# A change to a kernel

A Trainium2 kernel in raw Bass. Each change is traced through the code before it is run; then its result is given, and at the end why.

## The inputs

From the reference program:

~~~python
D_MODEL = 2048
BATCH = 1
SEQ = 256
DEPTH = 2
GRID_W = 64
HEAD_DIM = 128
A_HEADS = 8
A_KV_HEADS = 2
B_HEADS = 4
B_Q_LORA = 512
B_KV_LORA = 256
B_NOPE = 128
B_ROPE = 64
B_V = 128
C_HEADS = 4
WIN_ROWS = 8
WIN_COLS = 16
D_MIX = A_HEADS * HEAD_DIM + B_HEADS * B_V + C_HEADS * HEAD_DIM
Q_BLOCK = 128
ROPE_THETA = 10000.0
NORM_EPS = 1e-6
IN_SPLITS = (
    A_HEADS * HEAD_DIM,
    A_KV_HEADS * HEAD_DIM,
    A_KV_HEADS * HEAD_DIM,
    A_HEADS * HEAD_DIM,
    B_Q_LORA,
    B_KV_LORA,
    B_ROPE,
    B_HEADS * B_V,
    C_HEADS * HEAD_DIM,
    C_HEADS * HEAD_DIM,
    C_HEADS * HEAD_DIM,
    C_HEADS * HEAD_DIM,
)
D_IN = sum(IN_SPLITS)
DEPTH_2 = 1
MIX_WIDTH = D_MODEL
NSA_HEAD_DIM = 64
NSA_HEADS = (MIX_WIDTH // 2) // NSA_HEAD_DIM
NSA_KV_HEADS = max(1, NSA_HEADS // 4)
NSA_GROUP = NSA_HEADS // NSA_KV_HEADS
NSA_WIDTH = NSA_HEADS * NSA_HEAD_DIM
NSA_KV_WIDTH = NSA_KV_HEADS * NSA_HEAD_DIM
CMP_LEN = 32
CMP_STRIDE = 16
CMP_HIDDEN = 128
EPS = 1e-6
def setup_inputs(seed=0):
    out = dict(first_inputs(seed))
    for name, value in second_inputs(seed + 1).items():
        if name != "x":
            out[name + "_2"] = value
    return out
def setup_inputs(seed=0):
    import zlib
    import numpy as np
    out = dict(_drawn_inputs(seed))
    spreads = {}
    factors = {'b_q_norm': 2.673,
     'b_ada_2': 7.85,
     'g_norm_mix_2': 8.0,
     'g_norm_ffn_2': 26.553,
     'g_norm_final_2': 8.058,
     'cmp_pe_k_2': 8.0,
     'cmp_pe_v_2': 43.693,
     'cmp_k_w1_2': 3.299,
     'cmp_k_w2_2': 3.147,
     'g_nsa_out_2': 64.0,
     'g_ret_out_2': 8.0,
     'peer_u_2': 2.669}
    for name, (base, spread) in spreads.items():
        noise = np.random.default_rng([zlib.crc32(name.encode()), seed]).standard_normal(out[name].shape)
        drawn = base * np.exp(spread * noise) if base else spread * noise
        out[name] = __import__('jax').numpy.asarray(drawn.astype(out[name].dtype))
    for name, factor in factors.items():
        out[name] = (out[name] * factor).astype(out[name].dtype)
    return out
~~~

## The kernel

This version passes the check below. Parts that the changes do not touch are left out, as marked.

~~~python
from contextlib import ExitStack
import numpy as np
import concourse.bass as bass
from concourse import mybir
P = 128
F32 = mybir.dt.float32
F32R = mybir.dt.float32r
BF16 = mybir.dt.bfloat16
U32 = mybir.dt.uint32
ALU = mybir.AluOpType
ACT = mybir.ActivationFunctionType
AX = mybir.AxisListType.X
SEQ, DM = 256, 2048
# ... lines 14 to 16 left out
HD = 128
# ... lines 18 to 20 left out
NSA_HEADS, NSA_D = 16, 64
CMP_LEN, CMP_STRIDE = 32, 16
NCMP = (SEQ - CMP_LEN) // CMP_STRIDE + 1
RET_HEADS = 8
PEER_HEADS, KEYS, TOPK = 8, 128, 16
PAIRS = PEER_HEADS * TOPK
MODS = 6
R = 4
# ... lines 29 to 38 left out
PARTS = 4
PART = KEYS // PARTS
PART_G = PART // R
# ... lines 42 to 46 left out
BATCH = 8
assert SEQ // BATCH == PART
ADA_CG = MODS * DM // 512
ADA_H = KD // 2
ADA_TM, ADA_FM, ADA_WO = 3, 2, 2
ADA_LAYER = ADA_TM + ADA_FM + ADA_WO
ADA_TM2, ADA_FM2, ADA_WO2 = 3, 5, 2
A_TM2 = LAYERS * ADA_LAYER
A_FM2 = A_TM2 + ADA_TM2
A_WO2 = A_FM2 + ADA_FM2
assert A_WO2 + ADA_WO2 == ADA_CG
ADA_UNIT = DM // 2
ADA_UNITS = ADA_CG * ADA_H
MOD_CUTS = (0, 4 * A_TM2, 4 * A_WO2, 4 * ADA_CG)
A_Q, A_K, A_V, B_CQ, C_V, B_CKV, B_KR, TM_W = 0, 1024, 1280, 1536, 2048, 2560, 2816, 3072
QK_HEADS = 10
GATE_CHUNKS = 16
C_Q, C_K, FM_C = 16, 20, 24
V_S, V_W, V_R, TM2_W = 0, 256, 512, 1536
NQ, KC, VC, KS, KW, RQ, RK, RG, FM2_C = 0, 8, 10, 12, 14, 16, 24, 32, 40
NGATE = 3 * NSA_HEADS
SMALL = {}
_at = 0
for _name, _n in (("ident", P), ("one", 1), ("pow", 32), ("g_pre", 4 * KD), ("b_qn", 2 * 4), ("b_kvn", 2 * 2),
                  ("b_ada", MODS * KD), ("iota", P)):
    SMALL[_name] = (_at, _n)
    _at += _n
SMALL_W = _at
CONST1 = {}
_at = 0
for _name, _n in (("cos", T * 128), ("sin", T * 128), ("cos_b", T * 64), ("sin_b", T * 64),
                  ("g_qk", LAYERS * 2 * 128), ("nbr", SEQ)):
    CONST1[_name] = (_at, _n)
    _at += _n
CONST1_W = _at
CONST2 = {}
_at = 0
for _name, _n in (("dist", 3 * P), ("cmp_bias", NSA_HEADS * T * NCMP), ("w_gate", KD * NGATE), ("row_ok", T),
                  ("w2k", P), ("w2v", NSA_D), ("pe", 2 * CMP_LEN), ("g_nsa", 8), ("g_ret", 8)):
    CONST2[_name] = (_at, _n)
    _at += _n
CONST2_W = _at
DECAY_W = RET_HEADS * 3 * P
SLOPES = np.exp2(-8.0 * (np.arange(NSA_HEADS, dtype=np.float32) + 1.0) / NSA_HEADS).astype(np.float32)
def nsa_chunk(h):
    g, r = h // 4, h % 4
    return (g // 2) * 4 + r, g % 2
class Steps:
    def __init__(self, eng, sem):
        self.eng, self.sem, self.base, self.n = eng, sem, 0, 0
    def region(self, base):
        self.base, self.n = base, 0
    def __call__(self, ins):
        ins.then_inc(self.sem, 1)
        self.n += 1
    def done(self):
        self.eng.wait_ge(self.sem, self.base + self.n)
DVE_STEPS, POOL_STEPS = 52, 7
HH = 4480
WH = HH + 2 * KD * SEQ
WL = WH + 2 * UNIT
ACTS = WL + 2 * UNIT
GATE_PARTS = 3
TOKEN_COLS = 128
def block(nc, stream, ada, cond, small, const1, const2, decays, keys, nbr_bias, g_post, g_final, x, out):
    ctx = ExitStack()
    def sb(name, shape, dt=F32):
        return ctx.enter_context(nc.sbuf_tensor(name, shape, dt))
    def sem(name):
        return ctx.enter_context(nc.semaphore(name))
    with ctx:
        X = sb("X", [P, T, DM])
        ring = sb("ring", [P, R, UNIT])
        aring = sb("aring", [P, 2, ADA_UNIT])
        SM = sb("SM", [P, SMALL_W])
        mod = sb("mod", [P, MODS * KD])
        mod_parts = sb("mod_parts", [P, ADA_UNITS])
        gsc = sb("gsc", [P, 2, KD])
        stat = sb("stat", [P, 384])
        with ExitStack() as before_experts:
            BIG = before_experts.enter_context(nc.sbuf_tensor("BIG", [P, 2 * PART * SEQ + ACTS], F32))
        pairs = []
# ... lines 129 to 141 stand in the diff
        wh, wl = sb("wh", [P, 2, UNIT], F32R), sb("wl", [P, 2, UNIT], F32R)
        act_e = [sb("act0", [P, PART, SEQ]), sb("act1", [P, PART, SEQ])]
        ps = ctx.enter_context(nc.psum_tensor("ps", [P, 8, 512], F32))
        def area(at, *dims, buf=BIG):
            n = int(np.prod(dims))
            v = buf[:, at:at + n]
            if len(dims) == 1:
                return v
            names = "abcd"[:len(dims)]
            spec = "p (" + " ".join(names) + ") -> p " + " ".join(names)
            return v.rearrange(spec, **dict(zip(names, dims)))
        def small_of(name, *dims):
            at, n = SMALL[name]
            return area(at, *(dims or (n,)), buf=SM)
        ident, one, power = small_of("ident"), small_of("one"), small_of("pow")
        g_pre = small_of("g_pre", 4, KD)
        g_cq, g_ckv = small_of("b_qn", 2, 4), small_of("b_kvn", 2, 2)
        Xn = area(ACTS, T, DM)
        hT = area(ACTS + 6144, KD, SEQ)
        Y = area(ACTS, T, DM)
        crow = area(256, 2, ADA_UNIT)
        PT = area(ACTS, T, TM_W)
        PF = area(ACTS + 6144, FM_C, SEQ)
        OT = PF[:, 0:KD, :]
        ROT, C1 = ACTS + 12288, ACTS + 14848
        rot1, rot2 = area(ROT, QK_HEADS, HD), area(ROT + 1280, QK_HEADS, HD)
        junk = [area(ROT + 1280, 512), area(ROT, 512)]
        krot = area(0, 2, T, 64)
        qkT = area(WH, QK_HEADS, SEQ)
        cqT, ckvT = area(WH + 2560, 4, SEQ), area(WH + 3584, 2, SEQ)
        qnT, qpT = area(WL, 4, SEQ), area(WL + 1024, 4, SEQ)
        knT, kpT = area(WL + 2048, 4, SEQ), area(WL + 3072, SEQ)
        prob, probT = area(HH, 4, T, SEQ), area(HH + 2048, 4, T, SEQ)
        nbias = area(HH + 4096, 4, T, SEQ)
        vB = area(HH + 6144, T, 512)
        qpe, qpe2 = area(HH + 7168, T, 4, 64), area(HH + 7680, T, 4, 64)
        gpost = area(ACTS + 6144 + KD * SEQ, DM)
        lsquares = area(ROT, T, 512)
        def c1(name, *dims):
            at, n = CONST1[name]
            return area(C1 + at, *(dims or (n,)))
        PT2 = area(ACTS, T, TM2_W)
        PF2 = area(ACTS + 3072, FM2_C, SEQ)
        C2 = ACTS + 13312
        KCZ = C2 + CONST2_W
        kcz = area(KCZ, 4, 16)
        hid = area(KCZ + 64, 2, 64)
        vcmp = area(KCZ + 192, 4, NSA_D)
        cprob = area(KCZ + 448, T * NSA_HEADS, NCMP)
        OT2 = [PF2[:, NQ:NQ + 8, :], PF2[:, RG:RG + 8, :]]
        decay3 = [area(256 + DM, 4, 3 * P), area(WL + 1536, 4, 3 * P)]
        cprobT = area(HH, T * NSA_HEADS, P)
        nprob = [area(HH, 4, 3 * P), area(HH + 1536, 4, 3 * P)]
        ntmp = area(HH + 3072, T, 4, NSA_D)
        cmp_in = [area(HH + 4096, 4, CMP_LEN, NCMP), area(HH + 6016, 4, CMP_LEN, NCMP)]
        yret = area(HH + 4096, T * RET_HEADS, HD)
# ... lines 198 to 201 left out
        def c2(name, *dims):
            at, n = CONST2[name]
            return area(C2 + at, *(dims or (n,)))
        flat = [act_e[i][:, :, :].rearrange("p a b -> p (a b)") for i in range(2)]
        table = area(2 * SEQ * 2, 2304)
        side = aring[:, :, :].rearrange("p a b -> p (a b)")
        qP = area(0, 16, SEQ, buf=flat[0])
        score = area(0, T, 16, KEYS, buf=flat[1])
        cand = area(4096, PEER_HEADS, TOPK, TOPK, buf=flat[1])
        match = area(6144, PEER_HEADS, TOPK, TOPK, buf=flat[1])
        half_v = area(0, 16, TOPK, buf=table)
        half_i = area(256, 16, TOPK, buf=table).bitcast(U32)
        half_f = area(512, 16, TOPK, buf=table)
        top_v = area(768, PEER_HEADS, TOPK, buf=table)
        pick = area(896, PEER_HEADS, TOPK, buf=table).bitcast(U32)
        pick_i = area(1024, PEER_HEADS, TOPK, buf=table).bitcast(U32)
        pick_j = area(1152, PEER_HEADS, TOPK, buf=table).bitcast(U32)
        pick_fi = area(1280, PEER_HEADS, TOPK, buf=table)
        pick_fj = area(1408, PEER_HEADS, TOPK, buf=table)
        route = area(1536, 3, T, PAIRS, buf=table)
        gsum = [area(76, PART, BATCH, buf=stat), area(0, PART, BATCH, buf=spare)]
        gate_left = area(0, SEQ, buf=spare)
        keyT = area(0, 16, KEYS, buf=side)
# ... lines 225 to 227 left out
        ysum2 = area(HH + KD * SEQ, T, DM // 2)
# ... lines 229 to 249 left out
        tm_free, fm_free = sem("tm_free"), sem("fm_free")
# ... lines 251 to 253 left out
        dve_step, pool_step = sem("dve_step"), sem("pool_step")
# ... lines 255 to 278 left out
        hi_done, lo_done = sem("hi_done"), sem("lo_done")
        hh_done, hl_done = sem("hh_done"), sem("hl_done")
        nh_done, nl_done = sem("nh_done"), sem("nl_done")
        hot_step, sum_step, hot_done, g_full, g_used = sem("hot_step"), sem("sum_step"), sem("hot_done"), sem("g_full"), sem("g_used")
# ... lines 283 to 313 left out
        def _(pe):
            mm = pe.matmul
# ... lines 316 to 321 left out
            def rows_group(g, n, pair):
                pe.wait_ge(tm_free, n + 1)
                for s in range(R):
                    split(g, s)
                    for t in range(T):
                        tok = slice(t * P, (t + 1) * P)
                        for kk in range(4):
# ... lines 329 to 331 left out
                            mm(o, hh[:, k, tok], wh[:, s % 2, w], start=first, stop=False)
                            mm(o, hh[:, k, tok], wl[:, s % 2, w], start=False, stop=False)
                            last = mm(o, hl[:, k, tok], wh[:, s % 2, w], start=False, stop=end)
                    last.then_inc(unit_done, 1)
            def up(g, c, n):
# ... lines 337 to 339 left out
                for k in range(KD):
                    w = slice(k * P, (k + 1) * P)
                    mm(o, wh[:, c % 2, w], hh[:, k, :], start=(k == 0), stop=False)
                    mm(o, wh[:, c % 2, w], hl[:, k, :], start=False, stop=False)
                    last = mm(o, wl[:, c % 2, w], hh[:, k, :], start=False, stop=(k == KD - 1))
# ... lines 345 to 358 left out
            with pe.Fori(0, LAYERS) as l:
# ... lines 360 to 370 left out
                for b in range(5):
                    for half in range(2):
                        for t in range(T):
                            at = (2 * b + half) * HD
                            last = pe.transpose(ps[:, b, half * SEQ + t * P:half * SEQ + (t + 1) * P],
                                                PT[:, t, at:at + HD], ident)
                    last.then_inc(tr_full, 1)
                for b in range(5, 8):
                    for half in range(2):
                        k = 2 * (b - 5) + half
                        at = B_CQ + k * P if k < 4 else B_CKV + (k - 4) * P
                        for t in range(T):
                            last = pe.transpose(ps[:, b, half * SEQ + t * P:half * SEQ + (t + 1) * P],
                                                PT[:, t, at:at + P], ident)
# ... lines 385 to 388 left out
                for c in range(4):
                    for k in range(4):
                        last = mm(ps[:, c // 2, (c % 2) * SEQ:(c % 2 + 1) * SEQ],
# ... lines 392 to 395 left out
                for t in range(T):
                    for k in range(4):
                        last = mm(ps[:, 4, t * 256:(t + 1) * 256], cqT[:, k, t * P:(t + 1) * P],
# ... lines 399 to 405 left out
                for c in range(4):
                    for k in range(2):
                        last = mm(ps[:, 2 + c // 2, (c % 2) * SEQ:(c % 2 + 1) * SEQ],
                                  ring[:, 2, k * 1024 + c * P:k * 1024 + (c + 1) * P], ckvT[:, k, :],
                                  start=(k == 0), stop=(k == 1))
                for t in range(T):
                    for k in range(2):
                        last = mm(ps[:, 5 + t, :], ckvT[:, k, t * P:(t + 1) * P],
# ... lines 414 to 425 left out
                def scores(i):
                    for h in range(4):
                        for t in range(T):
                            o = ps[:, h, t * SEQ:(t + 1) * SEQ]
                            q = slice(t * P, (t + 1) * P)
                            if i < 2:
                                last = mm(o, qkT[:, 4 * i + h, q], qkT[:, 8 + i, :], start=True, stop=True)
                            elif i == 2:
                                mm(o, qnT[:, h, q], knT[:, h, :], start=True, stop=False)
                                last = mm(o, qpT[0:64, h, q], kpT[0:64, :], start=False, stop=True)
                            else:
                                last = mm(o, PF[:, C_Q + h, q], PF[:, C_K + h, :], start=True, stop=True)
                    last.then_inc(s_full, 1)
                scores(0)
                for i in range(4):
# ... lines 441 to 451 left out
                    for h in range(4):
                        for kt in range(T):
# ... lines 454 to 456 left out
                            last = mm(ps[:, 4 + h // 2, (h % 2) * SEQ:(h % 2 + 1) * SEQ], v, probT[:, h, kt, :],
# ... lines 458 to 469 left out
            for t in range(T):
                for k in range(KD):
                    last = mm(ps[:, 4, t * NGATE:(t + 1) * NGATE], hT[:, k, t * P:(t + 1) * P],
# ... lines 473 to 479 left out
            for w in range(2):
                pe.wait_ge(cin_done, w + 1)
                for u in range(2):
                    unit(G_CMP, 2 * w + u)
                    for j in range(16):
                        last = mm(ps[:, 4 + 3 * w, 0:4 * NCMP], ring[:, 2 * w + u, j * P:(j + 1) * P],
# ... lines 486 to 488 left out
            mm(ps[:, 5, 0:4 * NCMP], c2("w2k"), hid[:, 0, 0:4 * NCMP], start=True, stop=True).then_inc(kc_full, 1)
            pe.wait_ge(hid_done, 2)
            for q in range(4):
                last = mm(ps[0:NCMP, 6, q * NSA_D:(q + 1) * NSA_D], hid[:, 1, q * NCMP:(q + 1) * NCMP],
# ... lines 493 to 496 left out
            for t in range(T):
                for h in range(NSA_HEADS):
                    c, half = nsa_chunk(h)
                    at = (t * NSA_HEADS + h) * NCMP
                    last = mm(ps[:, 7, at:at + NCMP], PF2[:, NQ + c, t * P:(t + 1) * P],
# ... lines 502 to 508 left out
            for j in range(T * NSA_HEADS):
                h = j % NSA_HEADS
                last = mm(ps[:, j // 8, (j % 8) * NSA_D:(j % 8 + 1) * NSA_D], cprobT[0:NCMP, j, :],
# ... lines 512 to 515 left out
            def nscores(i):
                g, br = i // 2, i % 2
                for r in range(4):
                    c, half = nsa_chunk(4 * g + r)
                    k = kz[:, br, half * 2 + g // 2, :]
                    mm(ps[:, r, 0:P], PF2[:, NQ + c, 0:P], k[:, 0:P], start=True, stop=True)
                    last = mm(ps[:, r, P:3 * P], PF2[:, NQ + c, P:SEQ], k, start=True, stop=True)
                last.then_inc(n_full, 1)
            def rscores(i):
                for r in range(4):
                    q, k = PF2[:, RQ + 4 * i + r, :], PF2[:, RK + 4 * i + r, :]
                    mm(ps[:, r, 0:SEQ], k[:, 0:P], q, start=True, stop=True)
                    last = mm(ps[:, r, SEQ:3 * P], k[:, P:SEQ], q[:, P:SEQ], start=True, stop=True)
# ... lines 529 to 532 left out
            for i in range(8):
# ... lines 534 to 541 left out
                    if i < 6:
                        nscores(i + 2)
                    else:
                        rscores(0)
                pe.wait_ge(n_pt, 2 * (i + 1))
                v = [PT2[:, kt, (V_W if br else V_S) + g * NSA_D:(V_W if br else V_S) + (g + 1) * NSA_D] for kt in range(2)]
                for r in range(4):
                    mm(ps[:, 4, r * NSA_D:(r + 1) * NSA_D], nprobT[:, r, 0:P], v[0], start=True, stop=True)
                    o = ps[:, 4, (4 + r) * NSA_D:(5 + r) * NSA_D]
                    mm(o, nprobT[:, r, P:2 * P], v[0], start=True, stop=False)
                    last = mm(o, nprobT[:, r, 2 * P:3 * P], v[1], start=False, stop=True)
                last.then_inc(n_pv, 1)
                pe.wait_ge(n_out, i + 1)
            for i in range(2):
                pe.wait_ge(r_ready, i + 1)
                if i == 0:
                    rscores(1)
                else:
                    pe.wait_ge(yret_done, 1)
                for r in range(4):
                    h = 4 * i + r
                    v = [PT2[:, st, V_R + h * HD:V_R + (h + 1) * HD] for st in range(2)]
                    o = ps[:, 4 + r // 2, (r % 2) * SEQ:(r % 2 + 1) * SEQ]
                    a = nprob[i % 2][:, r, :]
                    mm(o[:, 0:P], a[:, 0:P], v[0], start=True, stop=True)
                    mm(o[:, P:SEQ], a[:, P:SEQ], v[0], start=True, stop=False)
                    last = mm(o[:, P:SEQ], a[:, SEQ:3 * P], v[1], start=False, stop=True)
                last.then_inc(n_pv, 1)
            for kind in range(2):
                pe.wait_ge(n_normed, kind + 1)
                if kind == 0:
                    pe.wait_ge(yret_done, 2)
                for c in range(8):
                    for t in range(T):
                        src = (onsa[:, t * NSA_HEADS + 2 * c:t * NSA_HEADS + 2 * c + 2, :].rearrange("p a b -> p (a b)")
                               if kind == 0 else yret[:, t * RET_HEADS + c, :])
                        last = pe.transpose(ps[:, 4 * kind + c // 2, (c % 2) * SEQ + t * P:(c % 2) * SEQ + (t + 1) * P],
                                            src, ident)
                    if c % 2:
                        last.then_inc(ot_full, 1)
            pe.wait_ge(ot_done, 16)
            def gate_row(j, bank):
                for k in range(KD):
                    last = mm(ps[:, bank + k // 4, (k % 4) * P:(k % 4 + 1) * P],
                              mod[:, j * KD + k:j * KD + k + 1].to_broadcast([P, P]), ident, start=True, stop=True)
                return last
            pe.wait_ge(mod_done, 2)
            gate_row(2, 4).then_inc(g1_full, 1)
            operand(LAYERS + 1)
            for i in range(WO_G):
                rows_group(G_WO2 + i, N_WO2 + i, i % 2)
            prenorm(LAYERS + 1)
            def batch(n, b, bank):
# ... lines 595 to 602 stand in the diff
                b0 = (q - 1) * PART
                if q > 1:
                    pe.wait_ge(y_used, 2 * (q - 1))
                with pe.Fori(0, PART_G) as i:
                    for c in range(R):
                        if q:
                            batch(i * R + (b0 + c), c % 2, 2 * (c % 2))
                        up(i + g0, c, i * R + (n0 + c))
            def down(g, c, first, last_unit):
                split(g, c)
                for t in range(T):
                    tok = slice(t * P, (t + 1) * P)
                    passes = [(stage_h, wh), (stage_h, wl), (stage_l, wh)]
                    for j, (lhs, rhs) in enumerate(passes):
                        for d in range(4):
                            last = mm(ps[:, 4 * t + d, :], lhs[:, c % 2, tok], rhs[:, c % 2, d * 512:(d + 1) * 512],
                                      start=first and j == 0, stop=last_unit and j == 2, skip_group_check=True)
                last.then_inc(unit_done, 1)
            def down_quarter(q):
                pe.wait_ge(g_used, (q + 1) * PART)
                pe.wait_ge(fm_free, N_U + min(q + 2, PARTS) * PART + R)
                if q == PARTS - 1:
                    pe.wait_ge(y_used, 2 * PARTS)
                g0 = G_OF[f"V{q}"]
                for c in range(R):
                    down(g0, c, c == 0, False)
                with pe.Fori(g0 + 1, g0 + PART_G - 1) as g:
                    for c in range(R):
                        down(g, c, False, False)
                for c in range(R):
                    down(g0 + PART_G - 1, c, False, c == R - 1)
            def down_half_unit(g, c, p, first, last_unit):
                split(g, c)
                for i2 in range(2):
                    for t in range(T):
                        tok = slice(t * P, (t + 1) * P)
                        for j, (part, rhs) in enumerate(((0, wh), (0, wl), (1, wh))):
                            for d in range(2):
                                at = i2 * (DM // 2) + d * 512
                                last = mm(ps[:, 4 * t + 2 * p + d, :], pairs[c % 2][:, part, i2, tok], rhs[:, c % 2, at:at + 512],
                                          start=first and i2 == 0 and j == 0, stop=last_unit and i2 == 1 and j == 2,
                                          skip_group_check=True)
                last.then_inc(unit_done, 1)
            def down_halves(q):
                pe.wait_ge(g_used, (q + 1) * PART)
                pe.wait_ge(fm_free, N_U + PARTS * PART + R)
                for p in range(2):
                    g0, n0 = G_OF[HALVED] + p * PASS_G, (q + 1) * PART + p * PASS_G * R
                    if p:
                        pe.wait_ge(g_used, n0)
                        pe.wait_ge(y_used, 2 * q + 2)
                    def slots(i, first, end):
                        for c in range(R):
# ... lines 656 to 667 left out
            for t in range(T):
                for j in range(16):
                    last = mm(ps[:, 4 * t + j // 4, (j % 4) * P:(j % 4 + 1) * P], qP[:, j, t * P:(t + 1) * P],
# ... lines 671 to 689 left out
        def _(act):
# ... lines 691 to 704 left out
            def halves(src):
                return [src[:, 0:8, :], src[:, 8:16, :]]
# ... lines 707 to 720 left out
            def rows_out(dst, g, col, pair):
                act.wait_ge(unit_done, g * R + R)
                f(dst[:, :, bass.ds(col, 512)], ps[:, 2 * pair:2 * pair + 2, :], ACT.Copy).then_inc(tm_free, 1)
# ... lines 724 to 735 left out
            with act.Fori(0, LAYERS) as l:
# ... lines 737 to 782 left out
                high_operand(halves(OT))
# ... lines 784 to 796 left out
            high_operand(halves(hT))
# ... lines 798 to 848 left out
            high_operand(halves(hT))
# ... lines 850 to 853 left out
            def high_pair(g, c, chunk):
                high(g, c)
                f(pairs[c % 2][:, 0, :, :], act_e[0][:, bass.ds(chunk, 2), :], ACT.Copy).then_inc(hi_done, 1)
            def down_halves(q):
                for p in range(2):
# ... lines 859 to 862 left out
                    for c in range(R - 1):
                        high_pair(g0 + PASS_G - 1, c + 1, PART - 2 * R + 2 * (c + 1))
                    if p == 0:
                        high_pair(g0 + PASS_G, 0, 0)
                    else:
                        high(G_OF["V3"], 0)
                        act.wait_ge(g_used, PARTS * PART)
# ... lines 870 to 876 left out
            def up_quarter(q):
# ... lines 878 to 887 left out
                g, chunk = g0 + PART_G - 1, PART - R
# ... lines 889 to 897 left out
                elif q == PARTS - 1:
                    act.wait_ge(g_used, q * PART)
                    high_pair(g + 1, 0, 0)
                else:
                    high(g + 1, 0)
                    act.wait_ge(g_used, q * PART)
# ... lines 904 to 933 left out
        def _(pool):
            steps = Steps(pool, pool_step)
            pl = nc.gpsimd
            def rsqrt(parts, mean, out_ap, signal):
# ... lines 938 to 941 left out
                pl.tensor_tensor(out_ap, mean, power[:, 0:mean.shape[-1]], ALU.pow).then_inc(signal, 1)
# ... lines 943 to 953 left out
            with pool.Fori(0, LAYERS) as l:
# ... lines 955 to 967 left out
                pl.tensor_tensor(nb8, nb8, c1("nbr")[:, None, :].to_broadcast([P, 8, SEQ]), ALU.add).then_inc(bias_masked, 1)
# ... lines 969 to 1004 left out
        def _(dve):
# ... lines 1006 to 1020 left out
            def halves(src):
                return [src[:, 0:8, :], src[:, 8:16, :]]
            def low_operand(parts, use):
                for half in range(2):
                    k = slice(half * 8, half * 8 + 8)
                    dve.wait_ge(hh_done, use * 2 + (half + 1))
                    tt(hl[:, k, :], parts[half], hh[:, k, :].bitcast(F32), ALU.subtract).then_inc(hl_done, 1)
                dve.wait_ge(hl_done, use * 2 + 2)
                dve.sem_inc(dve_passed, 1)
            def low(g, c):
                dve.wait_ge(hi_done, g * R + (c + 1))
                return tt(wl[:, c % 2, :], ring[:, c, :], wh[:, c % 2, :].bitcast(F32), ALU.subtract)
            def next_low(g, c):
                low(g + (c + 1) // R, (c + 1) % R).then_inc(lo_done, 1)
            def modulation(cg, h):
# ... lines 1036 to 1038 left out
                stt(w, w, 1.0, crow[:, h % 2, :], ALU.mult, ALU.mult,
                    accum_out=mod_parts[:, bass.ds(u, 1)]).then_inc(a_used, 1)
            def take_modulation(part):
# ... lines 1042 to 1047 left out
                tt(mod[:, cols], mod[:, cols], small_of("b_ada")[:, cols], ALU.add).then_inc(mod_done, 1)
            def rotate(dst, src, tmp, cos, sin, heads, half):
                def split(a):
                    return a.rearrange("p h (a s n) -> p h a s n", a=2, s=2)
                n = cos.shape[-1]
                c3 = cos[:, None, :].to_broadcast([P, heads, n])
                s5 = sin.rearrange("p (a s n) -> p a s n", a=2, s=2)
                for s in range(2):
                    st(tt(split(tmp)[:, :, :, s, :], split(src)[:, :, :, 1 - s, :],
                          s5[:, None, :, s, :].to_broadcast([P, heads, 2, half]), ALU.mult))
# ... lines 1058 to 1069 left out
            with dve.Fori(0, LAYERS) as l:
# ... lines 1071 to 1076 left out
                for b in range(8):
                    dve.wait_ge(nh_done, l * 8 + (b + 1))
                    for k in (2 * b, 2 * b + 1):
                        ins = stt(hl[:, k, :], ps[:, b, (k % 2) * SEQ:(k % 2 + 1) * SEQ], gcol[:, k:k + 1],
                                  hh[:, k, :].bitcast(F32), ALU.mult, ALU.subtract)
# ... lines 1082 to 1099 left out
                def latents():
                    for t in range(T):
                        for at, n, j in ((B_CQ, 512, 20), (B_CKV, 256, 22)):
                            st(ts(PT[:, t, at:at + n], PT[:, t, at:at + n], rsq[:, j + t:j + t + 1], None, ALU.mult))
# ... lines 1104 to 1108 left out
                def gains(t):
                    qk = PT[:, t, 0:QK_HEADS * HD].rearrange("p (h d) -> p h d", d=HD)
                    st(tt(rot1, qk, rsq[:, 10 * t:10 * t + 10].unsqueeze(2).to_broadcast([P, QK_HEADS, HD]), ALU.mult))
                    st.done()
                    st(tt(rot1[:, 0:8], rot1[:, 0:8], g_qk[:, l, 0, :].unsqueeze(1).to_broadcast([P, 8, HD]), ALU.mult))
                    st(tt(rot1[:, 8:10], rot1[:, 8:10], g_qk[:, l, 1, :].unsqueeze(1).to_broadcast([P, 2, HD]), ALU.mult))
# ... lines 1115 to 1180 left out
                for i in range(4):
# ... lines 1182 to 1185 left out
                    tt(p8, p8, rinv[:, i % 2, :].unsqueeze(2).to_broadcast([P, 8, SEQ]), ALU.mult).then_inc(p_ready, 1)
# ... lines 1187 to 1200 left out
                low_operand(halves(OT), l)
# ... lines 1202 to 1223 left out
            low_operand(halves(hT), LAYERS)
# ... lines 1225 to 1240 left out
            for w, chunk in ((0, KC), (1, VC)):
                dve.wait_ge(zeroed, w + 2)
                for half in range(2):
                    rows = slice(half * 64, half * 64 + 64)
                    for gp in range(2):
                        for a in range(2):
                            src = PF2[rows, chunk + gp, :].rearrange("p (n b) -> p b n", b=16)[:, :, a:a + NCMP]
                            last = tt(cmp_in[w][rows, half * 2 + gp, 16 * a:16 * a + 16, :], src,
                                      pe_cols[rows, w, 16 * a:16 * a + 16].unsqueeze(2).to_broadcast([64, 16, NCMP]), ALU.add)
# ... lines 1250 to 1273 left out
            tt(cprob, cprob, cmx.unsqueeze(2).to_broadcast([P, 32, NCMP]), ALU.subtract).then_inc(cs_done, 1)
# ... lines 1275 to 1289 left out
            tt(onsa, ps[:, 0:4, :].rearrange("p b (j d) -> p (b j) d", d=NSA_D),
               cw.unsqueeze(2).to_broadcast([P, 32, NSA_D]), ALU.mult).then_inc(co_done, 1)
# ... lines 1292 to 1313 left out
            for i in range(8):
# ... lines 1315 to 1328 left out
                st(tt(ntmp.rearrange("p t r d -> p (t r) d"), ps[:, 4, :].rearrange("p (j d) -> p j d", d=NSA_D),
                      rinv[:, i % 2, :].unsqueeze(2).to_broadcast([P, 8, NSA_D]), ALU.mult))
# ... lines 1331 to 1340 left out
            tt(onsa, onsa, cw.unsqueeze(2).to_broadcast([P, 32, NSA_D]), ALU.mult).then_inc(n_normed, 1)
# ... lines 1342 to 1346 left out
            st(tt(yret, yret, crs[:, 0:16].unsqueeze(2).to_broadcast([P, 16, HD]), ALU.subtract))
# ... lines 1348 to 1354 left out
            tt(yret, yret, cw[:, 0:16].unsqueeze(2).to_broadcast([P, 16, HD]), ALU.mult).then_inc(n_normed, 1)
# ... lines 1356 to 1365 left out
                    modulation(i + A_WO2, j)
            take_modulation(2)
            dve.wait_ge(mod_done, 3)
            scales(1, 4)
            dve.wait_ge(tm_free, N_WO2 + WO_G + 2)
            dve.wait_ge(g1_full, 1)
            row = ps[:, 4:8, :].rearrange("p a b -> p (a b)")
            for t in range(T):
                st(tt(Y[:, t, :], Y[:, t, :], row, ALU.mult))
                st.done()
                tt(X[:, t, :], X[:, t, :], Y[:, t, :], ALU.add).then_inc(x_done, 1)
            dve.wait_ge(x_done, T * (LAYERS + 2))
            prenorm(LAYERS + 1, lambda k: gsc[:, 1, k:k + 1], lambda k: mod[:, 3 * KD + k:3 * KD + k + 1])
            def low_v(g, c, q):
                low(g, c)
                chunk = (g - G_OF[f"V{q}"]) * R + c
                tt(stage_l[:, c % 2, :], act_e[q % 2][:, chunk, :], stage_h[:, c % 2, :].bitcast(F32),
                   ALU.subtract).then_inc(lo_done, 1)
            dve.wait_ge(ht_done, KD * 2)
            low_operand(halves(hT), LAYERS + 2)
            with dve.Fori(G_WQ, G_WQ + WQ_G) as g:
                for c in range(R):
                    low(g + (c + 1) // R, (c + 1) % R).then_inc(lo_done, 1)
            dve.wait_ge(sc_full, 1)
            v.tensor_copy(score[:, 1].rearrange("p a b -> p (a b)"), ps[:, 4:8, :].rearrange("p a b -> p (a b)")).then_inc(sc_done, 1)
            dve.wait_ge(sc_done, 2)
            ahead_n = [0]
            def ahead():
                if ahead_n[0] < PART:
                    ahead_n[0] += 1
                    u = G_OF["U0"] * R + ahead_n[0]
                    low(u // R, u % R).then_inc(lo_done, 1)
            def top16(rows, values, indices):
                n = len(rows)
                for j in range(n):
                    st(v.max(values[j][:, 0:8], rows[j]))
                ahead()
                st.done()
                for j in range(n):
                    st(v.max_index(indices[j][:, 0:8], values[j][:, 0:8], rows[j]))
                ahead()
                st.done()
                for j in range(n):
                    st(v.match_replace(rows[j], values[j][:, 0:8], rows[j], -3.0e38))
                ahead()
                st.done()
                for j in range(n):
                    st(v.max(values[j][:, 8:16], rows[j]))
                ahead()
                st.done()
                for j in range(n):
                    st(v.max_index(indices[j][:, 8:16], values[j][:, 8:16], rows[j]))
# ... lines 1418 to 1424 stand in the diff
                st(v.tensor_copy(half_f, half_i))
                hv = half_v.rearrange("p (h s) k -> p h s k", s=2)
                st(tt(cand, hv[:, :, 0, :].unsqueeze(3).to_broadcast([P, PEER_HEADS, TOPK, TOPK]),
                      hv[:, :, 1, :].unsqueeze(2).to_broadcast([P, PEER_HEADS, TOPK, TOPK]), ALU.add))
                st.done()
                top16([cand[:, h].rearrange("p a b -> p (a b)") for h in range(PEER_HEADS)],
                      [top_v[:, h, :] for h in range(PEER_HEADS)], [pick[:, h, :] for h in range(PEER_HEADS)])
                st(ts(pick_i, pick, 4, None, ALU.logical_shift_right))
                st(ts(pick_j, pick, 15, None, ALU.bitwise_and))
                st.done()
                st(v.tensor_copy(pick_fi, pick_i))
                st(v.tensor_copy(pick_fj, pick_j))
                st.done()
                hf = half_f.rearrange("p (h s) k -> p h s k", s=2)
                for s, which in ((0, pick_fi), (1, pick_fj)):
                    shape = [P, PEER_HEADS * TOPK, TOPK]
                    m3 = match.rearrange("p h a b -> p (h a) b")
                    st(tt(m3, which.rearrange("p h k -> p (h k)").unsqueeze(2).to_broadcast(shape),
                          iota16[:, None, :].to_broadcast(shape), ALU.is_equal))
                    st.done()
                    st(tt(match, match, hf[:, :, s, :].unsqueeze(2).to_broadcast([P, PEER_HEADS, TOPK, TOPK]), ALU.mult))
                    st.done()
                    st(v.tensor_reduce(route[:, s, t, :], m3, AX, ALU.add))
                    ahead()
                    st.done()
                gates = route[:, 2, t, :].rearrange("p (h k) -> p h k", h=PEER_HEADS)
                tt(gates, top_v, top_v[:, :, 0:1].to_broadcast([P, PEER_HEADS, TOPK]), ALU.subtract).then_inc(rexp_in, 1)
            while ahead_n[0] < PART:
                ahead()
            for t in range(T):
                gates = route[:, 2, t, :].rearrange("p (h k) -> p h k", h=PEER_HEADS)
                dve.wait_ge(rexp_done, t + 1)
                st(v.tensor_reduce(hs[:, 0:8], gates, AX, ALU.add))
                st.done()
                st(v.reciprocal(hs[:, 8:16], hs[:, 0:8]))
                st.done()
# ... lines 1461 to 1486 stand in the diff
                v.tensor_reduce(gsum[b], src[:, :, :, 0:GATE_PARTS], AX, ALU.add).then_inc(sum_step, 1)
            def gated(q, n, t0, b):
                dve.wait_ge(sum_step, n + 1)
                o = act_e[q % 2][:, :, bass.ds(t0, BATCH)]
                tt(o, o, gsum[b], ALU.mult).then_inc(g_used, 1)
            def first_batch(q):
                hot_first(0, 0)
                hot_second(q, q * PART, 0, 0)
            def gate_slot(q, n, t0, c, bank=0, apart=2):
                hot_first(t0 + BATCH, (c + 1) % 2)
                hot_second(q, n + 1, t0 + BATCH, (c + 1) % 2)
                gate_sum(n, bank + apart * (c % 2), c % 2)
                gated(q, n, t0, c % 2)
            def gate_slots(q, g, i):
                for c in range(R):
                    gate_slot(q, i * R + (q * PART + c), i * R * BATCH + c * BATCH, c)
                    low(g + (c + 1) // R, (c + 1) % R).then_inc(lo_done, 1)
            def take_sum(q):
                y = ysum[q % 2]
                dve.wait_ge(g2_done, 1)
                tt(y[:, 1, :], ps[:, 4:8, :].rearrange("p a b -> p (a b)"), gate2row, ALU.mult).then_inc(y_used, 1)
            def add_sum(q):
                y = ysum[q % 2]
                dve.wait_ge(y_used, 2 * (q + 1) + 2 * (q // 3))
                st(tt(y[:, 0, :], y[:, 0, :], gate2row, ALU.mult))
                st.done()
                for t in range(T):
                    tt(X[:, t, :], X[:, t, :], y[:, t, :], ALU.add).then_inc(x_done, 1)
                dve.wait_ge(x_done, T * (LAYERS + 3 + q + q // 3))
            def low_pair(g, c, chunk):
                low(g, c)
                tt(pairs[c % 2][:, 1, :, :], act_e[0][:, bass.ds(chunk, 2), :], pairs[c % 2][:, 0, :, :].bitcast(F32),
                   ALU.subtract).then_inc(lo_done, 1)
            def take_half(p):
                dve.wait_ge(unit_done, (G_OF[HALVED] + (p + 1) * PASS_G) * R)
                tt(ysum2[:, 1, :], ps[:, 4 + 2 * p:6 + 2 * p, :].rearrange("p a b -> p (a b)"),
                   gate2row[:, p * (DM // 2):(p + 1) * (DM // 2)], ALU.mult).then_inc(y_used, 1)
            def add_half(p):
                cols = slice(p * (DM // 2), (p + 1) * (DM // 2))
                dve.wait_ge(y_used, 2 * (PARTS - 2) + 2 * (p + 1))
                st(tt(ysum2[:, 0, :], ysum2[:, 0, :], gate2row[:, cols], ALU.mult))
                st.done()
                for t in range(T):
                    tt(X[:, t, cols], X[:, t, cols], ysum2[:, t, :], ALU.add).then_inc(x_done, 1)
                dve.wait_ge(x_done, T * (LAYERS + 5 + p))
            def down_halves(q):
                for p in range(2):
                    g0, b0 = G_OF[HALVED] + p * PASS_G, p * PASS_G * R
                    n0, bank = (q + 1) * PART + b0, 2 * (1 - p)
                    if p:
                        take_half(0)
                    with dve.Fori(0, PASS_G - 1) as i:
                        for c in range(R):
                            gate_slot(q + 1, i * R + (n0 + c), i * (R * BATCH) + (b0 + c) * BATCH, c, bank, 4)
# ... lines 1541 to 1544 left out
                    for c in range(R):
                        n, t0 = n0 + i * R + c, (b0 + i * R + c) * BATCH
                        if p == 0 or c < R - 1:
                            gate_slot(q + 1, n, t0, c, bank, 4)
                        if c < R - 1:
                            low_pair(g0 + i, c + 1, PART - 2 * R + 2 * (c + 1))
                        elif p == 0:
                            low_pair(g0 + i + 1, 0, 0)
                        else:
                            gate_sum(n, bank + 4 * (c % 2), c % 2)
                            gated(q + 1, n, t0, c % 2)
                            dve.wait_ge(g_used, PARTS * PART)
                            low_v(G_OF["V3"], 0, q + 1)
            def up_quarter(q):
# ... lines 1559 to 1562 left out
                dve.wait_ge(fm_free, N_U + q * PART + R)
# ... lines 1564 to 1568 left out
                g, n, t0 = g0 + PART_G - 1, q * PART - R, SEQ - R * BATCH
                for c in range(R - 1):
                    gate_slot(q - 1, n + c, t0 + c * BATCH, c)
                    low(g, c + 1).then_inc(lo_done, 1)
                gate_sum(n + R - 1, 2 * ((R - 1) % 2), (R - 1) % 2)
                gated(q - 1, n + R - 1, t0 + (R - 1) * BATCH, (R - 1) % 2)
                dve.wait_ge(g_used, q * PART)
# ... lines 1576 to 1596 left out
            dve.wait_ge(fm_free, N_U + PARTS * PART + R)
# ... lines 1598 to 1608 left out
def rows_units(w):
    g = w.shape[1] // 512
    return w.reshape(4, 4, P, g, 512).transpose(3, 0, 2, 1, 4).reshape(4 * g, P, UNIT)
def cols_units(w):
    c = w.shape[1] // P
    return w.reshape(KD, P, c, P).transpose(2, 1, 0, 3).reshape(c, P, UNIT)
def padded(*parts):
    u = np.zeros((1, P, UNIT), np.float32)
    at = 0
    for p in parts:
        p = p.reshape(P, -1)
        u[0, :, at:at + p.shape[1]] = p
        at += p.shape[1]
    return u
def by_tile(w):
    return w.reshape(-1, P, w.shape[1]).transpose(1, 0, 2)
# ... lines 1625 to 1627 left out
def weight_stream(a):
# ... lines 1629 to 1659 left out
    u = a["peer_u_2"][0].reshape(KEYS, KEYS, KD, P).transpose(1, 3, 2, 0).reshape(KEYS, P, UNIT)
    v = a["peer_v_2"][0].reshape(KEYS, KEYS, DM).transpose(1, 0, 2)
    for name in EXPERT_ORDER:
        q = int(name[1])
        w = (u if name[0] == "U" else v)[q * PART:(q + 1) * PART]
        if name == HALVED:
            w = w.reshape(PART // 2, 2, P, 2, DM // 2).transpose(3, 0, 2, 1, 4).reshape(PART, P, UNIT)
        units.append(w)
    s = np.concatenate(units, axis=0)
    assert s.shape[0] == GROUPS * R, (s.shape, GROUPS * R)
    return s
def fill(spec, width, values):
    o = np.zeros((P, width), np.float32)
    for name, (at, n) in spec.items():
        o[:, at:at + n] = values[name]
# ... lines 1675 to 1687 left out
def host(a):
# ... lines 1689 to 1691 left out
    small = fill(SMALL, SMALL_W, {
# ... lines 1693 to 1695 left out
        "b_ada": col(b_ada), "iota": np.arange(P, dtype=np.float32)[None, :],
# ... lines 1697 to 1734 left out
    return {
        "stream": weight_stream(a), "ada": np.ascontiguousarray(ada), "cond": np.ascontiguousarray(rep(a["c_2"])), "small": small, "const1": const1,
        "const2": const2, "decays": np.ascontiguousarray(decay.astype(np.float32)),
        "keys": np.ascontiguousarray(a["peer_sub_keys_2"][0].reshape(16, KEYS, P).transpose(2, 0, 1).reshape(P, -1)),
# ... lines 1739 to 1742 left out
def kernel(**inputs):
# ... lines 1744 to 1747 left out
    args = [nc.dram_tensor(f"in_{n}", v.shape, F32, kind="ExternalInput").ap() for n, v in arrays.items()]
# ... lines 1749 to 1752 left out
~~~

## The check

Each version is built for the chip and then run in the instruction-level simulator with its race detector on. The run must end, and the outputs must be finite and agree with the reference within bounds. A version can fail by a data race, a semaphore race, a deadlock, NaN or inf, wrong values, a read of memory that it has not written, or a refusal by the build. The simulator fills memory that was never written with NaN and refuses most reads of bytes that still belong to an earlier tile.

## Change 1, to the kernel above

~~~diff
--- before.py
+++ after.py
@@ -129,13 +129,13 @@
         with ExitStack() as before_stage:
             pairs.append(before_stage.enter_context(nc.sbuf_tensor("pairs0", [P, 2, 2, SEQ], F32R)))
         stage_h, stage_l = sb("stage_h", [P, 2, SEQ], F32R), sb("stage_l", [P, 2, SEQ], F32R)
-        hot1 = sb("hot1", [P, 2, KEYS, BATCH], BF16)
-        hot2 = sb("hot2", [P, 2, GATE_PARTS, PART, BATCH], BF16)
-        equal2 = sb("equal2", [P, 2, PART, BATCH], BF16)
+        hot1 = sb("hot1", [P, 2, BATCH, KEYS], BF16)
+        hot2 = sb("hot2", [P, 2, GATE_PARTS, BATCH, PART], BF16)
+        equal2 = sb("equal2", [P, 2, BATCH, PART], BF16)
         spare = sb("spare", [P, 256])
-        iota8 = sb("iota8", [P, KEYS, BATCH], BF16)
-        gate_parts = sb("gate_parts", [P, GATE_PARTS, SEQ], BF16)
-        index = sb("index", [P, 2, SEQ], BF16)
+        iota_row = sb("iota_row", [P, KEYS], BF16)
+        gate_parts = sb("gate_parts", [P, SEQ * GATE_PARTS * 2], BF16)
+        index = sb("index", [P, 2, SEQ, 2], BF16)
         with ExitStack() as before_hh:
             pairs.append(before_hh.enter_context(nc.sbuf_tensor("pairs1", [P, 2, 2, SEQ], F32R)))
         hh, hl = sb("hh", [P, KD, SEQ], F32R), sb("hl", [P, KD, SEQ], F32R)
@@ -595,8 +595,8 @@
                 pe.wait_ge(hot_done, n + 1)
                 for j in range(BATCH):
                     at = (j % 4) * TOKEN_COLS
-                    last = mm(ps[:, bank + j // 4, at:at + GATE_PARTS * PART], hot1[:, b, :, j],
-                              hot2[:, b, :, :, j].rearrange("p a b -> p (a b)"), start=True, stop=True)
+                    last = mm(ps[:, bank + j // 4, at:at + GATE_PARTS * PART], hot1[:, b, j, :],
+                              hot2[:, b, :, j, :], start=True, stop=True)
                 last.then_inc(g_full, 1)
             def up_quarter(q):
                 g0, n0 = G_OF[f"U{q}"], N_U + q * PART
@@ -1418,7 +1418,7 @@
                 ahead()
                 st.done()
             iota16 = small_of("iota")[:, 0:TOPK]
-            st(v.tensor_copy(iota8[:, :, :], small_of("iota").unsqueeze(2).to_broadcast([P, KEYS, BATCH])))
+            st(v.tensor_copy(iota_row[:, :], small_of("iota")))
             for t in range(T):
                 top16([score[:, t, j, :] for j in range(16)], [half_v[:, j, :] for j in range(16)],
                       [half_i[:, j, :] for j in range(16)])
@@ -1461,26 +1461,39 @@
                 tt(gates, gates, hs[:, 8:16].unsqueeze(2).to_broadcast([P, PEER_HEADS, TOPK]), ALU.mult).then_inc(routed, 1)
                 dve.wait_ge(routed, t + 1)
             dve.wait_ge(rt_full, 1)
-            st(v.tensor_copy(gate_parts[:, 0, :], ps[:, 2, 0:SEQ]))
-            st(v.tensor_copy(index[:, :, :], ps[:, 0:2, 0:SEQ]))
+            gate_at = gate_parts[:, :].rearrange("p (n g t two) -> p n g t two", g=GATE_PARTS, t=BATCH, two=2)
+            def twice(row):
+                return row.rearrange("p (n t) -> p n t", t=BATCH).unsqueeze(3).to_broadcast([P, SEQ // BATCH, BATCH, 2])
+            def of_batches(row):
+                return row.rearrange("p (n t) -> p n t", t=BATCH)
+            st(v.tensor_copy(gate_at[:, :, 0, :, :], twice(ps[:, 2, 0:SEQ])))
+            st(v.tensor_copy(index[:, :, :, :], ps[:, 0:2, 0:SEQ].unsqueeze(3).to_broadcast([P, 2, SEQ, 2])))
             st.done()
-            st(tt(gate_left, ps[:, 2, 0:SEQ], gate_parts[:, 0, :], ALU.subtract))
+            st(tt(of_batches(gate_left), of_batches(ps[:, 2, 0:SEQ]), gate_at[:, :, 0, :, 0], ALU.subtract))
             st.done()
-            st(v.tensor_copy(gate_parts[:, 1, :], gate_left))
+            st(v.tensor_copy(gate_at[:, :, 1, :, :], twice(gate_left)))
             st.done()
-            st(tt(gate_parts[:, 2, :], gate_left, gate_parts[:, 1, :], ALU.subtract))
+            for two in range(2):
+                st(tt(gate_at[:, :, 2, :, two], of_batches(gate_left), gate_at[:, :, 1, :, two], ALU.subtract))
             st.done()
-            def token(table, t0, n):
-                return table[:, bass.ds(t0, BATCH)].unsqueeze(1).to_broadcast([P, n, BATCH])
+            def pairs_of(table, t0, n):
+                return table[:, bass.ds(t0, BATCH), :].unsqueeze(2).to_broadcast([P, BATCH, n // 2, 2])
+            def halves(row):
+                return row.rearrange("p t (a two) -> p t a two", two=2)
+            def counts(a, n):
+                row = iota_row[:, a:a + n].rearrange("p (a two) -> p a two", two=2)
+                return row.unsqueeze(1).to_broadcast([P, BATCH, n // 2, 2])
             def hot_first(t0, b):
-                tt(hot1[:, b, :, :], token(index[:, 0, :], t0, KEYS), iota8[:, :, :], ALU.is_equal)
+                tt(halves(hot1[:, b, :, :]), pairs_of(index[:, 0, :, :], t0, KEYS), counts(0, KEYS), ALU.is_equal)
             def hot_second(q, n, t0, b):
-                tt(equal2[:, b, :, :], token(index[:, 1, :], t0, PART), iota8[:, q * PART:(q + 1) * PART, :],
+                tt(halves(equal2[:, b, :, :]), pairs_of(index[:, 1, :, :], t0, PART), counts(q * PART, PART),
                    ALU.is_equal).then_inc(hot_step, 1)
                 dve.wait_ge(hot_step, n + 1)
-                shape = [P, GATE_PARTS, PART, BATCH]
-                tt(hot2[:, b, :, :, :], equal2[:, b, :, :].unsqueeze(1).to_broadcast(shape),
-                   gate_parts[:, :, bass.ds(t0, BATCH)].unsqueeze(2).to_broadcast(shape), ALU.mult).then_inc(hot_done, 1)
+                tt(hot2[:, b, :, :, :].rearrange("p g t (a two) -> p (g t) a two", two=2),
+                   equal2[:, b, :, :].rearrange("p t s -> p (t s)").unsqueeze(1).to_broadcast([P, GATE_PARTS, BATCH * PART]),
+                   gate_parts[:, bass.ds(t0 * (2 * GATE_PARTS), BATCH * GATE_PARTS * 2)].rearrange(
+                       "p (g two) -> p g two", two=2).unsqueeze(2).to_broadcast([P, GATE_PARTS * BATCH, PART // 2, 2]),
+                   ALU.mult).then_inc(hot_done, 1)
             def gate_sum(n, bank, b):
                 dve.wait_ge(g_full, n + 1)
                 src = ps[:, bank:bank + 2, :].rearrange("p k c -> p (k c)").rearrange("p (t s i) -> p i t s", t=BATCH, s=4)
~~~

### Trace

1. The hunks in order.
 - Hunk 1 alters allocations. `hot1`, `hot2` and `equal2` keep their sizes with batch and key axes swapped. `iota8` [KEYS, BATCH] becomes `iota_row` [KEYS], `gate_parts` grows to SEQ\*GATE_PARTS\*2, and `index` grows to [2, SEQ, 2].
 - Hunk 2 alters the matmul operands of `batch`: `hot1[:, b, j, :]` and `hot2[:, b, :, j, :]`, into the same PSUM columns.
 - Hunk 3 fills `iota_row`.
 - Hunk 4 fills `gate_at` and `index` from PSUM banks 0 to 2, and rewrites `hot_first` and `hot_second` with the same `hot_step` and `hot_done` increments.

2. Index arithmetic of hunk 4. One batch of `gate_at` holds 3\*8\*2 = 48 elements, and batch t0/8 starts at t0\*6, which is `t0 * (2 * GATE_PARTS)`. For t0 = 0, 128, 248 the starts are 0, 768, 1488, and 1488+48 = 1536 is the end. The view `(g two)` has 24 rows ordered part then token, matching `(g t)` of `hot2`. `equal2` flattened as (t s) is 256 elements repeated three times, in the same walk order. Values pair correctly.

3. Are the operands legal? `hot_first` has three free dimensions [8, 64, 2] on each side, as the `match` multiplications already have. In `hot_second` the first input is [P, 3, 256] against [P, 24, 16, 2]. Both count 768 elements, and both are three free dimensions or fewer. Whether the builder demands equal shapes is not printed, and the Trainium skill does not say. This stays a small risk. The matmul moving operand [P, 3, 32] covers 96 columns, within a bank: `at` is at most 384, so it ends at 480.

4. Reads of the new data. `index` and `gate_at[..0..]` are written, then `st.done()`, then `gate_left`, `st.done()`, part 1, `st.done()`, part 2 for both values of `two`, `st.done()`. All six sub-columns are written before `hot_second`. The PE waits on `hot_done >= n + 1`; `hot_first` precedes that increment on the same engine, as before. The hunk removes no wait.

5. Space and placement. `BIG` is entered in `before_experts` and released at once, so the later tensors are placed over it. Does the placement still match the constants? Before the change, in bytes after release of `pairs0`: `stage_h` 2048, `stage_l` 2048, `hot1` 4096, `hot2` 3072, `equal2` 1024, `spare` 1024, `iota8` 2048, `gate_parts` 1536, `index` 1024. The sum is 17920 bytes, or 4480 floats, exactly `HH = 4480`. `pairs1` is released before `hh`, so `hh` sat at BIG+HH. It follows that `wh` sat at WH = 12672, `wl` at WL = 16768, and `act0` at ACTS = 20864.

6. After the change, `iota_row` is 256 bytes, `gate_parts` 3072, `index` 2048. The sum is 18688 bytes, or 4672 floats. `HH` is not in the diff. So `hh` starts at 4672, `hl` at 8768, `wh` at 12864, `wl` at 16960, and `act0` at 21056, each 192 floats beyond its constant.

7. Does the space still suffice? The unshared tensors are X 16384, ring 32768, aring 8192, SM 1844, mod 384, mod_parts 768, gsc 128, stat 1536: 62004 bytes. The overlaid part was 37248 floats, 148992 bytes. The total was 210996 and becomes 211764. The Trainium skill's SBUF page gives about 208 KiB usable, 212992 bytes. It fits with small padding, so the build is not refused for space.

8. Does the table area hit the moved buffers? `table` is floats 1024 to 3328. `iota_row` is 3328 to 3392, `gate_parts` 3392 to 4160, `index` 4160 to 4672. `route` ends at 3328, so no new clash arises there. `gate_left` stays in `spare`, 3072 to 3328.

9. Does the shifted `wl` hit an area defined from ACTS? `wl` now spans floats 16960 to 21056, while `PT = area(ACTS, ...)` starts at 20864. The last 192 floats are `wl[:, 1, 1856:2048]`, lying on `PT[:, 0, 0:192]`. The same bytes are `Y[:, 0, 0:192]`, `Xn[:, 0, 0:192]` and `PT2[:, 0, 0:192]`.

10. Run the token-major projection with slots. The units of one group use c = 0, 1, 2, 3, and `low` writes `wl[:, c % 2, :]`, so c = 1 and c = 3 write slot 1 whole. When a group ends, `rows_out` copies 512 columns of PSUM to `dst[:, :, bass.ds(col, 512)]`. With columns taken in order, the first group fills PT columns 0 to 511. Unit 5 then has `low` write `wl[:, 1, :]`, replacing `PT[:, 0, 0:192]` by low parts of weights. Units 7, 9 and so on repeat it. The token-major width is 3072, six groups, so the last trip ends at unit 23. Even if columns 0 to 511 came last, the feature-major units in `up` read `wl[:, c % 2, w]` too and refill slot 1.

11. Is PT read afterwards? `pe.transpose(..., PT[:, t, at:at + HD], ident)` for head 0 reads columns 0 to 127, and `gains` reads `PT[:, t, 0:QK_HEADS * HD]`. Query head 0 and half of head 1 for tokens 0 to 127 thus hold weight residues. The residues are finite, small numbers. The same happens to `Y[:, 0, 0:192]` during the output projection and to `PT2[:, 0, 0:192]`, the V_S columns.

12. Could it appear first as a race? `rows_out` for group 0 needs `unit_done` of unit 3, and the high part of unit 5 needs slot 1 freed by the same unit. If the copy is issued before that high part, the DVE write follows through `hi_done`. The ACT loop and whatever takes squares of PT are in left-out lines. An unordered pair is possible there, while the overwrite happens either way.

13. Weighing. The one-hot rewrite is sound in value and order. The 768-byte growth moves `hh`, `hl`, `wh`, `wl` and `act_e` off the fixed constants, and `wl` overwrites live activations on every schedule. Forecast: finite but wrong outputs, with a data race the next likely report and a shape refusal in `hot_second` less likely.

Verdict before the run: it gives wrong values (chance of passing: 6 in 100).

### Result

The version failed with a data race.

~~~text
RaceCondition: Single-core race (core 0)
READ(BIG) without proper synchronization with prior op WRITE(wl) which is DVE instruction #71, but this READ is only synchronized with DVE instructions through #69.
Prior Instruction I-8774 : DVE TensorTensor wait:S[hi_done]>=R[DVE_tmp_8771] out=[dt.float32r@wl_set+2048:[[4096, 128], [1, 2048]]] in=[dt.float32@ring_set+2048:[[8192, 128], [1, 2048]], dt.float32@wh_set+2048:[[4096, 128], [1, 2048]]] op=AluOpType.subtract  update:S[lo_done]++1
Current Instruction I-8784 : DVE TensorTensor wait:S[tm_free]>=R[DVE_tmp_8781] out=[dt.float32@BIG_set+33152:[[37248, 128], [1, 1280]]] in=[dt.float32@BIG_set+20864:[[37248, 128], [1, 1280]], dt.float32@BIG_set+20864:[[37248, 128], [1, 1280]]] op=AluOpType.mult  update:S[dve_step]++1
~~~

## Trying a fix

Steps 6 and 9 found it: the prior write `wl_set+2048` ends 192 floats inside the current read `BIG_set+20864`, which is `PT[:, 0, 0:1280]`. `HH = 4480` must become 4672, the new float total. `WH`, `WL`, `ACTS` and `BIG` follow, so no per-area offset needs mending.

~~~diff
--- before.py
+++ after.py
@@ -103,5 +103,5 @@
         self.eng.wait_ge(self.sem, self.base + self.n)
 DVE_STEPS, POOL_STEPS = 52, 7
-HH = 4480
+HH = 4672
 WH = HH + 2 * KD * SEQ
 WL = WH + 2 * UNIT
~~~

With HH at 4672, `hh`, `wh`, `wl` and `act0` again start at HH, WH, WL and ACTS, and `PT` starts where `wl` ends. BIG grows to 37440 floats, the end that `act1` already reached, so the peak stays 211764 bytes. The remaining risks are a left-out literal tied to 4480, and the unequal operand shapes in `hot_second`, which the build accepted but the failed run had not reached. Both seem small. Chance of passing: 88 in 100.

The patched version passed the check.

The run confirms that moving `HH` with the new sizes is enough: the outputs agree and no second fault shows, though it was not run on a chip. The patch cures the fault, since `wl` and `PT` no longer share bytes; it adds no wait and gives up no part of the change. `HH` stays a literal, so the next resize needs the same mend unless `HH` is computed from the buffer sizes.

## Why change 1 failed

The deciding rule is in the message, which counts a read as covered only as far as the reader has synchronized. The order of two DVE instructions in one queue is not enough. Before the change `wl` ended exactly where `PT` begins, so no wait was needed.

A chip would be harmed. Even with a wait the read would take weight residues where live activations belong.

The trace in hindsight. The sums of steps 5, 6 and 9 hold. Step 13 went wrong, ranking wrong values first because the overwrite happens "on every schedule". It assumed that the run would reach the comparison, although the check has a race detector.

Step 12 followed only `rows_out` on ACT against `low` on DVE. For whatever takes the squares of `PT`, which is the reader in the message (both inputs are `BIG_set+20864` and the op is `mult`), it called an unordered pair "possible" and stopped, because the lines are left out. It never paired two DVE instructions. `low` is followed by `lo_done`, while `gains` reads `PT[:, t, 0:QK_HEADS * HD]` on DVE. `Steps.done()` waits on `dve_step` only, and elsewhere the code waits on its own semaphores before dependent DVE reads. That showed that queue order does not count.

Step 3's shape risk in `hot_second` is closed: the patched version has the same operands, builds and passes. The wrong values of steps 10 and 11 were not observed, because the failing run stopped at the race and the patched version lacks the overlap behind them.

To carry over. When a change resizes a buffer beneath hand-computed offsets, sum the new sizes against each base constant. If two names that are in use at the same time then share bytes, check each conflicting pair of accesses, at least one of them a write, for a wait or an explicit drain that covers the earlier one's completion, two DVE instructions included, before forecasting wrong values. A wait orders such a pair, but it does not bring back data that was overwritten.
